# A change to a kernel

A Trainium2 kernel in raw Bass. Each change is traced through the code before it is run; then its result is given, and at the end why.

## The inputs

From the reference program:

~~~python
D_MODEL = 1024
BATCH = 1
SEQ = 512
DEPTH = 2
N_MIXERS = 2
ALPHA = (2 * DEPTH) ** 0.25
BETA = (8 * DEPTH) ** -0.25
LN_EPS = 1e-5
N_A = (DEPTH + 1) // 2
N_B = DEPTH // 2
D_FF = 2816
ML_HEADS = 4
ML_DQK = D_MODEL // (2 * ML_HEADS)
ML_DV = D_MODEL // ML_HEADS
ML_QK = ML_HEADS * ML_DQK
ML_PROJ = 2 * ML_QK + 2 * D_MODEL + 4 * ML_HEADS
CHUNK = 64
HEAD_DIM = 64
N_Q_HEADS = D_MODEL // HEAD_DIM
N_KV_HEADS = 4
GROUP = N_Q_HEADS // N_KV_HEADS
WINDOW = 128
BLOCK = 128
AT_PROJ = (N_Q_HEADS + 2 * N_KV_HEADS) * HEAD_DIM
MASK_VALUE = -1e30
HG_HEADS = 4
HG_DIM = 128
HG_WIDTH = HG_HEADS * HG_DIM
HG_CHUNK = 64
NSA_HEADS = 8
NSA_KV_HEADS = 2
NSA_GROUP = NSA_HEADS // NSA_KV_HEADS
NSA_DIM = 64
NSA_WIDTH = NSA_HEADS * NSA_DIM
NSA_KV_WIDTH = NSA_KV_HEADS * NSA_DIM
CMP_LEN = 32
CMP_STRIDE = 16
CMP_HIDDEN = 256
SLC_LEN = 64
SLC_TOP = 16
SLC_QBLOCK = 32
WINDOW_2 = 512
SWA_QBLOCK = 128
N_BRANCH = 3
MIX_WIDTH = HG_WIDTH + NSA_WIDTH
ROPE_THETA = 10000.0
def setup_inputs(seed=0):
    out = dict(first_inputs(seed))
    for name, value in second_inputs(seed + 1).items():
        if name != "x":
            out[name + "_2"] = value
    return out
def setup_inputs(seed=0):
    import zlib
    import numpy as np
    out = dict(_drawn_inputs(seed))
    spreads = {}
    factors = {'ml_norm_g': 8.0,
     'at_sink': 8.0,
     'hg_lb_logits_2': 8.0,
     'q_gain_2': 7.082,
     'k_gain_2': 7.718,
     'cmp_pe_k_2': 7.852}
    for name, (base, spread) in spreads.items():
        noise = np.random.default_rng([zlib.crc32(name.encode()), seed]).standard_normal(out[name].shape)
        drawn = base * np.exp(spread * noise) if base else spread * noise
        out[name] = __import__('jax').numpy.asarray(drawn.astype(out[name].dtype))
    for name, factor in factors.items():
        out[name] = (out[name] * factor).astype(out[name].dtype)
    return out
~~~

## The kernel

This version passes the check below. Parts that the changes do not touch are left out, as marked.

~~~python
from contextlib import ExitStack
import numpy as np
import concourse.bass as bass
from concourse import mybir
P = 128
T = 512
D = 1024
KD = D // P
FF = 2816
KF = FF // P
ALPHA = 4 ** 0.25
LN_EPS = 1e-5
RMS_EPS = 1e-6
NEG = -1e30
UT = 8
NRAW = 4
NW = 4
# ... lines 18 to 23 stand in the diff
PRE = 6
POST = 14
PAIRS = (POST - PRE) // 2
OUT_ORDER = (1, 5, 2, 6, 3, 7, 4)
HAND = ("A11", "S1", "A12", "S2", "S4", "S3", "A22")
REST = {"S1": 5, "S2": 6, "S4": 7}
QUARTER = {"A11": (0, 0), "A12": (1, 0), "S3": (0, 1), "A22": (1, 1)}
PRODUCTS = {1: ("A11", "B11", 0, True), 2: ("A12", "B21", 0, False), 3: ("S4", "B22", 2, False), 4: ("A22", "T4", 1, False),
            5: ("S1", "T1", 2, True), 6: ("S2", "T2", 1, False), 7: ("S3", "T3", 1, False)}
FORM_AT = {"A11": (0, 0), "A12": (0, 1), "S1": (1, 0), "S2": (1, 1), "S4": (2, 0), "A22": (2, 1), "S3": (3, None)}
ALU = mybir.AluOpType
ACT = mybir.ActivationFunctionType
AX = mybir.AxisListType.X
F32 = mybir.dt.float32
F32R = mybir.dt.float32r
U32 = mybir.dt.uint32
ADD, SUB, MULT, MAX, MIN = ALU.add, ALU.subtract, ALU.mult, ALU.max, ALU.min
EXP, SQUARE, SQRT, COPY, IDENT, SILU, SIGM, LN, ABS, TANH = (
    ACT.Exp, ACT.Square, ACT.Sqrt, ACT.Copy, ACT.Identity, ACT.Silu, ACT.Sigmoid, ACT.Ln, ACT.Abs, ACT.Tanh)
# ... lines 43 to 45 left out
V_SINK = 16
# ... lines 47 to 83 left out
    at, spans = 0, {}
# ... lines 85 to 89 left out
class Tally:
# ... lines 91 to 97 left out
    def up(self, name, *key, by=1):
        self.n[name] = self.n.get(name, 0) + by
        self.value[name, key] = self.n[name]
        return self.sem(name), by
    def also(self, name, *key):
        self.value[name, key] = self.n[name]
    def at(self, name, *key):
        return self.sem(name), self.value[name, key] if self.known else 1
# ... lines 106 to 112 left out
def f32(ap):
    return ap.bitcast(F32)
# ... lines 115 to 124 left out
class Chip:
    def __init__(self, nc, ctx, xin, xtin, wst, vec, row, tab, mats_in, gain, out):
        self.nc, self.xin, self.xtin, self.wst, self.vec, self.row, self.tab = nc, xin, xtin, wst, vec, row, tab
        self.mats_in, self.gain, self.out = mats_in, gain, out
        self.tally = Tally(lambda name: ctx.enter_context(nc.semaphore(name)))
        self.up, self.at, self.also = self.tally.up, self.tally.at, self.tally.also
        sb = self.sb = lambda name, shape, dt=F32, scope=ctx: scope.enter_context(nc.sbuf_tensor(name, shape, dt))
        self.ps = ctx.enter_context(nc.psum_tensor("ps", [P, 8, 512], F32))
        self.raw = [sb(f"raw{i}", [P, UT * P]) for i in range(NRAW)]
        self.whi = [sb(f"whi{i}", [P, UT * P], F32R) for i in range(NW)]
        self.wlo = [sb(f"wlo{i}", [P, UT * P], F32R) for i in range(NW)]
        self.xr = sb("xr", [P, 4, D])
        sb("pad0", [P, 48])
        self.xx = sb("xx", [P, 2 * KD * T], F32R)
        self.xh, self.xl = [self.xx[:, i * KD * T:(i + 1) * KD * T].rearrange("p (k t) -> p k t", t=T) for i in range(2)]
# ... lines 140 to 143 left out
        self.tmps = sb("tmp", [P, 5, T])
        self.tmp = [self.tmps[:, i, :] for i in range(5)]
# ... lines 146 to 148 left out
        self.source, self.sevens, self.freed, self.read, self.aside = [], [], {}, {}, {}
    def begin(self):
        self.tally.n = {}
        self.nhi = self.nlo = 0
    def bank(self, i):
        return self.ps[:, i, :]
    def col(self, c, n=1):
        return self.vc[:, c:c + n]
    def tabs(self, first, last=None):
        return self.tab[:, SPANS[first][0]:sum(SPANS[last or first])]
    def slot(self, u):
        return (u + 2 * FIRST7 * sum(u >= v for v in self.sevens)) % NW
    def hi(self, a, upto):
        while self.nhi <= min(upto, len(self.source) - 1):
            u = self.nhi
            self.one_hi(a, u)
            self.nhi += 1
    def one_hi(self, a, u):
        a.wait_ge(*self.at(f"raw{u % NRAW}", u))
        if u >= NW:
            a.wait_ge(*self.at(*self.freed.get(u, ("gemm", "unit", u - NW))))
        a.activation(self.whi[self.slot(u)][:, :], self.raw[u % NRAW][:, :], COPY).then_inc(*self.up("whi", u))
    def lo(self, v, upto):
        while self.nlo <= min(upto, len(self.source) - 1):
            u = self.nlo
            self.one_lo(v, u)
            self.nlo += 1
    def one_lo(self, v, u):
        v.wait_ge(*self.at("whi", u))
        v.tensor_tensor(self.wlo[self.slot(u)][:, :], self.raw[u % NRAW][:, :], f32(self.whi[self.slot(u)][:, :]), SUB).then_inc(*self.up("wlo", u))
    def fetch(self, s, u):
        into = self.raw[u % NRAW][:, :]
        if u in self.aside:
            into, event = self.aside[u]
            s.wait_ge(*self.at(*event))
        elif u >= NRAW:
            s.wait_ge(*self.at(*self.read.get(u - NRAW, ("wlo", u - NRAW))))
        s.dma_start(into, self.wst[self.source[u], :, :]).then_inc(*self.up(f"raw{u % NRAW}", u, by=16))
    def stored(self, h, i):
        return self.rows[:, i // 2, T * (i % 2):T * (i % 2) + T] if h else self.tmp[i]
    def w(self, u, j, n=1):
        return self.whi[self.slot(u)][:, j * P:(j + n) * P], self.wlo[self.slot(u)][:, j * P:(j + n) * P]
# ... lines 191 to 195 left out
    def halves(self, t, out, u, j, k, first, last):
        for b in range(2):
            sl = slice(b * HT, b * HT + HT)
            ins = self.three(t, out[:, sl], u, j, self.xh[:, k, sl], self.xl[:, k, sl], first and b == 0, last and b == 1)
        return ins
    def wide(self, t, out, u, k, i):
        sl = slice(i * P, i * P + P)
        wh, wl = self.w(u + k // 2, 4 * (k % 2), 4)
        t.matmul(out, self.xh[:, k, sl], wh, start=k == 0, stop=False)
        t.matmul(out, self.xh[:, k, sl], wl, start=False, stop=False)
        return t.matmul(out, self.xl[:, k, sl], wh, start=False, stop=k == KD - 1)
    def project(self, t, u, b, ks):
        if 0 in ks:
            t.wait_ge(*self.at("wlo", u))
        for k in ks:
            ins = self.halves(t, self.bank(b), u, k, k, k == 0, k == KD - 1)
            if k == KD - 1:
                ins.then_inc(*self.up("gemm", "unit", u))
# ... lines 214 to 254 stand in the diff
    def __init__(self, c, n, kind, by, first, row=None, then=None):
        self.c, self.n, self.kind, self.by, self.row, self.then = c, n, kind, by, row, then
        self.banks = (first, 4 - first)
    def start(self, u0, k):
        self.u0, self.k = u0, k
        self.end = u0 + k
        return self
    def bank(self, h, i):
        return self.c.bank(self.banks[h] + i)
    def turned(self, i, h):
        return self.c.bank(self.banks[0] + (2 * (i % 2) + h if self.kind else i))
    def source(self, i, h):
        z = self.c.z[i % 2] if self.kind == "rms" else self.c.xr[:, i, :]
        return z[:, 4 * P * h:4 * P * h + 4 * P]
# ... lines 269 to 274 left out
    def rows_s(self, s, done):
# ... lines 276 to 280 left out
        for j in range({"ln": 2, "rms": 1, None: 0}[self.kind]):
            r = self.row + 6 * j
            s.dma_start(c.rows[:, j, :], c.row[r:r + 1, :].broadcast_to([P, D])).then_inc(*c.up("rows", n, by=16))
    def tile_t(self, t, h, k, i, act):
# ... lines 285 to 291 left out
        ins = t.matmul(b, xl[:, sl], wh, start=False, stop=k == self.k - 1)
        if k == self.k - 1:
            ins.then_inc(*c.up("gemm", "out", self.n, h, i))
        elif k % 2 and i == 3:
            ins.then_inc(*c.up("gemm", "unit", u))
        if k % 2 and i == 3:
            c.also("gemm", "unit", u)
    def tensor(self, t, act, ready, between=None):
        c, K = self.c, self.k
        for h in range(2):
            whole = K if h == 0 else K - 2 * LAST
            for k in range(whole):
                if k % 2 == 0:
                    t.wait_ge(*c.at("wlo", self.unit(h, k)))
# ... lines 306 to 314 left out
        for i in range(4):
            for k in range(K - 2 * LAST, K):
                if i == 0 and k % 2 == 0:
                    t.wait_ge(*c.at("wlo", self.unit(1, k)))
# ... lines 319 to 328 left out
    def turn_t(self, t, i, h):
# ... lines 330 to 344 left out
        b, x = self.turned(i, h), self.source(i, h)
# ... lines 346 to 351 left out
    def lead_t(self, t, u0, banks):
        c, n = self.c, self.n
        for i in range(2):
            sl = slice(2 * i * P, 2 * i * P + 2 * P)
            t.wait_ge(*c.at("xl", n + 1, 2 * i + 1, 1))
            for m in range(4):
                if i == 0:
                    t.wait_ge(*c.at("wlo", u0 + m))
                for k in range(KD):
                    ins = c.three(t, banks[m][:, sl], u0 + m, k, c.xh[:, k, sl], c.xl[:, k, sl], k == 0, k == KD - 1)
                if i:
                    ins.then_inc(*c.up("gemm", "unit", u0 + m))
# ... lines 364 to 366 left out
    def lead_wide_t(self, t, u0, banks):
        c, n = self.c, self.n
        for part in range(2):
            t.wait_ge(*c.at("xl", n + 1, 2 * part + 1, 1))
            for k in range(KD):
                if part == 0 and k % 2 == 0:
                    t.wait_ge(*c.at("wlo", u0 + k // 2))
                for i in (2 * part, 2 * part + 1):
                    ins = c.wide(t, banks[i], u0, k, i)
                if part and k % 2:
                    ins.then_inc(*c.up("gemm", "unit", u0 + k // 2))
# ... lines 378 to 380 left out
    def add_v(self, v, h, i):
        c, n = self.c, self.n
        x, st = c.xr[:, i, 4 * P * h:4 * P * h + 4 * P], c.st[:, i, :]
        v.wait_ge(*c.at("gemm", "out", n, h, i))
        if n == 0 and h == i == 0:
            v.wait_ge(*c.at("xrin"))
        v.scalar_tensor_tensor(out=x, in0=self.bank(h, i), scalar=self.by, in1=x, op0=MULT, op1=ADD).then_inc(*c.up("res", n, h, i))
# ... lines 388 to 496 left out
    def square_a(self, a, h, i):
# ... lines 498 to 504 left out
        a.activation(c.tmp[4], x, SQUARE, accum_out=st[:, 2 * h:2 * h + 1]).then_inc(*c.up("nsq", n, h, i))
    def root_a(self, a, i):
# ... lines 507 to 515 left out
        a.activation(st[:, 14:15], st[:, 13:14], SQRT, bias=c.col(V_EPS)).then_inc(*c.up("nsd", n, i))
    def again_a(self, a, i):
        c, n = self.c, self.n
        x, st = c.xr[:, i, :], c.st[:, i, :]
        for h in range(2):
# ... lines 521 to 523 left out
            a.activation(c.tmp[4], x[:, 4 * P * h:4 * P * h + 4 * P], SQUARE, accum_out=st[:, 16 + h:17 + h]).then_inc(*c.up("nsq", n, h, i))
        a.wait_ge(*c.at("nsq", n, 1, i))
        a.activation(st[:, 18:19], st[:, 16:17], IDENT, bias=c.col(V_EPS + 1), scale=1.0 / D).then_inc(*c.up("nsq", n, "mean", i))
# ... lines 527 to 614 left out
class Ffn:
    units = 2 * KF + KF + 2
    def __init__(self, c, s, u0, before, nm, hf, hr, tz, zf, es, fb):
        self.c, self.s, self.u0, self.before = c, s, u0, before
# ... lines 619 to 638 left out
    def bank(self, j, i):
        if j >= 2:
            return self.c.bank(4 + (2 * j + i) % 4)
        return self.c.bank(2 * j + i + (self.before.banks[1] if self.before else 0))
# ... lines 643 to 650 left out
        at = HK * (j % 2 if half is None else half)
# ... lines 652 to 663 left out
    def raw(self, j, i):
        return self.c.raw[(self.u0 + 2 * j + i) % NRAW]
    def sources(self, row):
        out = row + 2 * KF
        piece = [[out + h * KF // 2 + (PRE + PAIRS * kh) // 2 + b for b in range(2)] for kh, h in ((0, 0), (0, 1), (1, 0), (1, 1))]
# ... lines 669 to 674 left out
    def hh(self, k):
        slot = k if k < PRE else (k - POST + PRE if k < POST + 4 else k - POST - 4)
# ... lines 677 to 746 left out
    def rows_t(self, t, h, k, i, first=False, last=False, event=None):
# ... lines 748 to 753 left out
        ins = t.matmul(b, hl[:, sl], wh, start=False, stop=last, skip_group_check=added)
        if event:
            ins.then_inc(*c.up("gemm", *event))
    def out_half_t(self, t, n, f, b, p):
# ... lines 758 to 767 left out
        if b:
            self.c.also("prod", self.s, "made", n, p)
# ... lines 770 to 792 left out
    def out_t(self, t):
        c, s, nm = self.c, self.s, self.nm
        n = nm.n
        for h in range(2):
            for k in range(PRE):
                u = self.unit_of(h, k)
                if k % 2 == 0:
                    t.wait_ge(*c.at("wlo", u))
# ... lines 801 to 811 left out
                if last:
                    c.also("gemm", "unit", u)
        self.seven_out_t(t)
        for k in range(POST, KF):
            u, last = self.unit_of(0, k), k == KF - 1
            if k % 2 == 0:
                t.wait_ge(*c.at("wlo", u))
# ... lines 819 to 821 left out
            if last:
                c.also("gemm", "unit", u)
        for i in range(4):
            if i % 2 == 0:
                t.wait_ge(*c.at("g2", s, "out", i // 2))
            for k in range(POST, KF):
                u, last = self.unit_of(1, k), k == KF - 1
                if i == 0 and k % 2 == 0:
                    t.wait_ge(*c.at("wlo", u))
# ... lines 831 to 838 left out
                        nm.turn_t(t, i - 1, 1)
                if (i, k) == (1, KF - 2) and not nm.kind:
                    nm.turn_t(t, 0, 1)
                self.rows_t(t, 1, k, i, False, last, ("out", n, 1, i) if last else ("unit", u) if k % 2 and i == 3 else None)
                if last and i == 3:
                    c.also("gemm", "unit", u)
        if not nm.kind:
            nm.turn_t(t, 3, 1)
    def tensor(self, t):
        c, s, u0 = self.c, self.s, self.u0
        for j in range(FIRST7):
            u = u0 + 2 * j
            if j < 2 and self.before:
                if j == 0:
# ... lines 853 to 864 stand in the diff
                    if k == 0:
                        t.wait_ge(*c.at("wlo", u + i))
                        if j >= 2:
                            t.wait_ge(*(c.at("gated", s, j - 2) if i else c.at("silu", s, j - 2)))
                    ins = c.halves(t, self.bank(j, i), u + i, k, k, k == 0, k == KD - 1)
                    if k == KD - 1:
                        ins.then_inc(*c.up("gemm", "unit", u + i))
        for j in range(FIRST7, KF):
            self.seven_t(t, j)
        self.out_t(t)
    def high_a(self, a, j, r):
        c, s = self.c, self.s
        if j == FIRST7 or r == 3 and j == FIRST7 + 1:
            a.wait_ge(*c.at("gemm", "unit", self.u0 + 2 * FIRST7 - NW + r))
        else:
            a.wait_ge(*c.at("prod", s, j - 2 if r == 3 else j - 1, (2, 6, 4, 7)[r]))
        whi = c.whi[self.tile(r)]
        if r == 0:
            u = self.u0 + 2 * j
            a.wait_ge(*c.at(f"raw{u % NRAW}", u))
            out, x = whi[:, :], self.raw(j, 0)[:, :]
        elif r == 1:
            a.wait_ge(*c.at("sum", s, j, 2))
            out, x = whi[:, :], self.es[:, 0:2, :].rearrange("p a n -> p (a n)")
        elif r == 2:
            a.wait_ge(*c.at("fbin", s, j))
            a.wait_ge(*c.at("sum", s, j, 4))
            out, x = whi[:, :], self.fb[:, :]
# ... lines 893 to 900 left out
    def silu_a(self, a, j):
        c, s = self.c, self.s
        if j < FIRST7:
            a.wait_ge(*c.at("gemm", "unit", self.u0 + 2 * j))
# ... lines 905 to 908 left out
        a.activation(c.tmp[2 + j % 2], self.bank(j, 0) if j < FIRST7 else self.both(j, 0), SILU).then_inc(*c.up("silu", s, j))
    def split_a(self, a, *ks):
        c, s = self.c, self.s
        for k in ks:
# ... lines 913 to 916 left out
            else:
                a.wait_ge(*c.at("gemm", "part", self.nm.n, 1, 3))
            a.wait_ge(*c.at("gated", s, k))
            a.activation(self.hh(k), self.hf[:, k, :], COPY).then_inc(*c.up("hh", s, k))
    def split_v(self, v, *ks):
        c, s = self.c, self.s
        for k in ks:
            v.wait_ge(*c.at("hh", s, k))
            v.tensor_tensor(self.hl(k), self.hf[:, k, :], f32(self.hh(k)), SUB).then_inc(*c.up("hl", s, k))
# ... lines 926 to 930 left out
    def hand_sum_v(self, v, name):
# ... lines 932 to 943 left out
        else:
            v.wait_ge(*c.at("sum", s, "hand", "S2"))
            ins = v.scalar_tensor_tensor(out=out, in0=self.hand_raw("S2"), scalar=-1.0, in1=a12, op0=MULT, op1=SUB)
        ins.then_inc(*c.up("sum", s, "hand", name))
    def hand_low_v(self, v, *names):
        c, s = self.c, self.s
        for name in names:
# ... lines 951 to 953 left out
            v.tensor_tensor(lo, self.hand_raw(name), f32(hi), SUB).then_inc(*c.up("flo", s, "hand", name))
    def out_sum_v(self, v, n, b):
# ... lines 956 to 958 left out
        if n == 1:
            for event in (("flo", s, KF - 1, 1), ("sum", s, KF - 1, 4)) if b else (("flo", s, KF - 1, 2),):
                v.wait_ge(*c.at(*event))
            for i in (u, u + 2):
                v.wait_ge(*c.at(f"raw{i % NRAW}", i))
            ins = v.tensor_tensor(x, w12, w11, SUB)
        elif n == 2:
            v.wait_ge(*c.at("flo", s, "out", 2 + b))
            v.wait_ge(*c.at(f"raw{(u + 6) % NRAW}", u + 6))
            ins = v.tensor_tensor(x, w22, x, SUB)
        elif n == 3:
            v.wait_ge(*c.at(f"raw{(u + 8) % NRAW}", u + 8))
            ins = v.tensor_tensor(x, x, w22, SUB)
        else:
            v.wait_ge(*c.at("sum", s, "out", 2, b))
            v.wait_ge(*c.at("flo", s, "out", 4 + b))
            ins = v.tensor_tensor(w21, w21, x, SUB)
        ins.then_inc(*c.up("sum", s, "out", n, b))
    def out_hi_a(self, a, *fs):
        c, s = self.c, self.s
        for f in fs:
            g, b = f // 2, f % 2
            a.wait_ge(*(c.at("gemm", "unit", self.s0 - NW + f) if f < NW else c.at("prod", s, "used", OUT_ORDER[(f - NW) // 2], b)))
            if g in (1, 3, 5, 6):
                a.wait_ge(*c.at("sum", s, "out", {1: 1, 3: 2, 5: 3, 6: 4}[g], b))
            else:
                u = self.s0 + {0: 0, 2: 4, 4: 6}[g] + b
                a.wait_ge(*c.at(f"raw{u % NRAW}", u))
            a.activation(self.out_form(f)[0][:, :], self.out_from(f), COPY).then_inc(*c.up("fhi", s, "out", f))
    def out_lo_v(self, v, *fs):
        c, s = self.c, self.s
        for f in fs:
            hi, lo = self.out_form(f)
            v.wait_ge(*c.at("fhi", s, "out", f))
            v.tensor_tensor(lo[:, :], self.out_from(f), f32(hi[:, :]), SUB).then_inc(*c.up("flo", s, "out", f))
    def part_v(self, v, h, i):
        c, nm = self.c, self.nm
        v.wait_ge(*c.at("gemm", "part", nm.n, h, i))
# ... lines 997 to 999 left out
        v.scalar_tensor_tensor(out=x, in0=nm.bank(h, i), scalar=nm.by, in1=x, op0=MULT, op1=ADD).then_inc(*c.up("part", nm.n, h, i))
    def out_seed_a(self, a, p):
        c, s = self.c, self.s
        a.wait_ge(*c.at("prod", s, "made", 1, p))
        a.wait_ge(*c.at("part", self.nm.n, 0, 2 * p + 1))
        a.activation(self.abe(p, 1), self.abe(p, 0), COPY, scale=-1.0).then_inc(*c.up("seed", s, "out", p))
    def out_e5_a(self, a, p):
        c, s = self.c, self.s
        a.wait_ge(*c.at("prod", s, "made", 5, p))
        a.wait_ge(*c.at("gated", s, KF - 2 + p))
        a.activation(c.tmp[2 + p], self.abe(p, 2), COPY).then_inc(*c.up("e5", s, "out", p))
    def out_u2c_a(self, a, p):
        c, s = self.c, self.s
        a.wait_ge(*c.at("prod", s, "made", 6, p))
        a.wait_ge(*c.at("g2", s, KF - 2 + p))
        a.wait_ge(*c.at("u2", s, KF - 2 + p))
        a.activation(c.tmp[p], self.abe(p, 1), COPY).then_inc(*c.up("u2c", s, "out", p))
    def out_g2_v(self, v, p):
        c, s = self.c, self.s
        v.wait_ge(*c.at("prod", s, "made", 3, p))
        v.wait_ge(*c.at("u2c", s, "out", p))
        v.scalar_tensor_tensor(out=self.abe(p, 2), in0=c.tmp[p], scalar=-1.0, in1=self.abe(p, 2), op0=MULT, op1=SUB).then_inc(
            *c.up("g2", s, "out", p))
    def out_u2_v(self, v, p):
        c, s = self.c, self.s
        v.wait_ge(*c.at("prod", s, "made", 7, p))
        v.wait_ge(*c.at("e5", s, "out", p))
        v.wait_ge(*c.at("part", self.nm.n, 1, 2 * p + 1))
        v.tensor_tensor(self.abe(p, 3), self.abe(p, 1), c.tmp[2 + p], ADD).then_inc(*c.up("u2", s, "out", p))
# ... lines 1029 to 1060 left out
        c.nhi = self.s0 + 10
# ... lines 1062 to 1112 left out
        c.nlo = self.s0 + 10
# ... lines 1114 to 1121 left out
    def scalar(self, a):
# ... lines 1123 to 1134 left out
        for j in range(FIRST7, KF):
# ... lines 1136 to 1148 left out
            a.activation(c.tmp[j % 2][:, HT:T], self.acc(j, 2), COPY).then_inc(*c.up("e5", s, j))
# ... lines 1150 to 1154 left out
            a.activation(c.tmp[j % 2][:, 0:HT], self.acc(j, 1), COPY).then_inc(*c.up("u2c", s, j))
# ... lines 1156 to 1164 left out
    def low_v(self, v, j, r):
        c, s = self.c, self.s
        hi, lo = c.whi[self.tile(r)], c.wlo[self.tile(r)]
# ... lines 1168 to 1176 left out
        v.tensor_tensor(lo, x, f32(hi), SUB).then_inc(*c.up("flo", s, j, r))
    def sum_v(self, v, j, n):
# ... lines 1179 to 1181 left out
        if n == 1:
            if j > FIRST7:
                v.wait_ge(*c.at("flo", s, j - 1, 1))
            v.wait_ge(*c.at(f"raw{(u + 1) % NRAW}", u + 1))
            ins = v.tensor_tensor(s1, w1, w2, ADD)
        elif n == 2:
# ... lines 1188 to 1190 left out
            v.wait_ge(*c.at(f"raw{u % NRAW}", u))
# ... lines 1192 to 1202 left out
    def gate_v(self, v, j):
        c, s = self.c, self.s
        v.wait_ge(*c.at("silu", s, j))
        if j < FIRST7:
            v.wait_ge(*c.at("gemm", "unit", self.u0 + 2 * j + 1))
        else:
            v.wait_ge(*c.at("prod", s, j, 4))
        v.tensor_tensor(self.hf[:, j, :], c.tmp[2 + j % 2], self.bank(j, 1) if j < FIRST7 else self.both(j, 1), MULT).then_inc(*c.up("gated", s, j))
    def u2_v(self, v, j):
# ... lines 1212 to 1214 left out
        v.tensor_tensor(self.acc(j, 1, 1), self.acc(j, 1), c.tmp[j % 2][:, HT:T], ADD).then_inc(*c.up("u2", s, j))
    def g2_v(self, v, j):
# ... lines 1217 to 1219 left out
        v.scalar_tensor_tensor(out=self.acc(j, 0, 1), in0=c.tmp[j % 2][:, 0:HT], scalar=-1.0, in1=self.acc(j, 2), op0=MULT,
                               op1=SUB).then_inc(*c.up("g2", s, j))
# ... lines 1222 to 1224 left out
    def t_v(self, v, q, out, x, y):
        c, s = self.c, self.s
        v.tensor_tensor(self.scratch(out), self.scratch(x), self.scratch(y), SUB).then_inc(*c.up("tsum", s, q))
    def tl_v(self, v, q):
        c, s = self.c, self.s
        hi, lo = self.moving(f"T{q}")
        v.wait_ge(*c.at("th", s, q))
        v.tensor_tensor(lo, self.scratch({1: 1, 2: 4, 3: 0, 4: 3}[q]), f32(hi), SUB).then_inc(*c.up("tl", s, q))
    def vector(self, v):
        c, s, u0 = self.c, self.s, self.u0
        c.lo(v, u0 + 3)
        v.wait_ge(*(c.at("xl", self.before.n + 1, 3, 1) if self.before else c.at("xl", "first", KD - 1)))
# ... lines 1237 to 1299 left out
    def more(self, s, unit):
# ... lines 1301 to 1305 left out
        s.dma_start(self.fb[:, HK:2 * HK], self.c.wst[self.c.source[self.u0 + 2 * j + 1], :, HK:2 * HK]).then_inc(*self.c.up("fbin", self.s, j, by=16))
# ... lines 1307 to 1322 left out
class Mlstm:
# ... lines 1324 to 1327 left out
        self.c, self.u0, self.before = c, u0, before
# ... lines 1329 to 1338 left out
        self.att, self.em = sb("at", [P, 256]), sb("em", [P, 256])
# ... lines 1340 to 1344 left out
        self.unit, self.first, u, chunk = {}, {}, u0, 0
# ... lines 1346 to 1355 left out
        self.slot = {name: p for p, name in enumerate(self.slots)}
# ... lines 1357 to 1375 left out
        for h, at in enumerate((50, 70, 93)):
# ... lines 1377 to 1390 left out
    def tensor(self, t):
        c = self.c
        up, at = c.up, c.at
        for kind, *a in self.steps:
            if kind == "mm":
# ... lines 1396 to 1406 left out
                if q % 4 == 0:
                    t.wait_ge(*at("wlo", u + q // 4))
# ... lines 1409 to 1419 left out
                if q % 4 == 3:
                    ins.then_inc(*up("gemm", "unit", u + q // 4))
# ... lines 1422 to 1427 left out
            elif kind == "S":
                h, i = a
                if i == 0:
                    for x in "qk":
                        t.wait_ge(*at("mev", self.slot[f"{x}{h}"]))
# ... lines 1433 to 1437 left out
            elif kind == "PV":
                h, j = a
                p, b = self.p[h % 2], 4 + 2 * (j % 2)
                if j == 0:
                    t.wait_ge(*at("mp", h, 3))
                    t.wait_ge(*at("mev", self.slot[f"v{h}"], 1))
# ... lines 1444 to 1471 left out
    def scalar(self, a_):
        c, a = self.c, a_
        up, at = c.up, c.at
        g, f, e1, e2 = c.tmp[0:4]
        for kind, *x in self.steps:
# ... lines 1477 to 1480 left out
            elif kind == "evac":
                p, = x
                name, u = self.slots[p], self.unit[p]
                if self.two(p):
                    h = int(name[1])
                    for i in range(2):
                        b = c.bank(self.banks[p][i]).rearrange("p (a n) -> p a n", n=256)
                        a.wait_ge(*(at("gemm", "unit", u + 1) if i else at("mhalf", p)))
# ... lines 1489 to 1495 left out
                a.wait_ge(*at("gemm", "unit", u))
                if name == "g":
                    a.activation(g, b, IDENT, bias=c.col(V_GB)).then_inc(*up("mev", p))
# ... lines 1499 to 1539 left out
            elif kind == "rs":
                h, = x
                a.wait_ge(*at("mmv", h, 3))
                a.activation(self.sd[:, h % 2, :, :], self.mv[:, h % 2, :, 1:2], SQRT, bias=c.col(V_EPS + 2), scale=4.0).then_inc(*up("msd", h))
            elif kind == "store":
                k, = x
                a.wait_ge(*at("mhT", k))
                a.activation(c.xh[:, k, :], c.bank(4 + k % 4), COPY, scale=c.col(V_MNG + k)).then_inc(*up("xh", "m", k))
    def vector(self, v):
        c = self.c
        up, at = c.up, c.at
        g, f, e1, e2 = c.tmp[0:4]
        for kind, *x in self.steps:
# ... lines 1553 to 1565 left out
            elif kind == "gD":
                v.wait_ge(*at("mg", "ln"))
                v.memset(e2[0:64, :], 1.0).then_inc(*up("mf", "ones"))
                v.scalar_tensor_tensor(out=f[0:64, :], in0=f[0:64, :], scalar=0.0, in1=e1[0:64, :], op0=MIN, op1=SUB).then_inc(*up("mf", "logf"))
# ... lines 1570 to 1573 left out
                v.tensor_tensor(self.fx, g[0:64, :], e1[0:64, :], SUB).then_inc(*up("mf", "fx"))
# ... lines 1575 to 1580 left out
                v.tensor_tensor(self.nm, self.nM, e1[0:64, :], SUB).then_inc(*up("mrows"))
# ... lines 1582 to 1615 left out
            elif kind == "gt":
                h, = x
                for j in range(4):
                    og = self.og[:, j, h, :]
                    v.wait_ge(*at("mev", self.slot[f"o{h}"], j // 2))
                    v.wait_ge(*at("mhn", h, j))
                    v.scalar_tensor_tensor(out=og, in0=og, scalar=1.0, in1=self.hh[h % 2][:, j, :], op0=ADD, op1=MULT).then_inc(*up("mgt", h, j))
            elif kind == "store":
                k, = x
                v.wait_ge(*at("xh", "m", k))
                v.scalar_tensor_tensor(out=c.xl[:, k, :], in0=c.bank(4 + k % 4), scalar=c.col(V_MNG + k), in1=f32(c.xh[:, k, :]),
                                       op0=MULT, op1=SUB).then_inc(*up("xl", "m", k))
    def gpsimd(self, g):
        c = self.c
        up, at = c.up, c.at
        for kind, *x in self.steps:
# ... lines 1632 to 1639 left out
            elif kind == "hn":
                h, = x
                g.wait_ge(*at("mrs", h))
                for j in range(4):
                    hh = self.hh[h % 2][:, j, :]
                    g.tensor_scalar(hh, hh, self.mv[:, h % 2, j, 0:1], self.sd[:, h % 2, j, :], SUB, MULT).then_inc(*up("mhn", h, j))
    def tables(self, s, after):
        c = self.c
        s.wait_ge(*c.at(*after))
        s.dma_start(self.tb[:, :], c.tabs("mle", "mge")).then_inc(*c.up("mtb", by=16))
    def more(self, s, unit):
        c = self.c
        for h, n in enumerate((10, 11, 15, 19)):
            if unit != self.u0 + n:
                continue
            if h == 0:
                s.wait_ge(*c.at("mrows"))
                s.dma_start(self.bounds, self.nM).then_inc(*c.up("mbounds", by=16))
# ... lines 1658 to 1660 left out
            for d in range(2):
                row = self.bounds[32 * d + h:32 * d + h + 1, :]
                s.dma_start(self.nb[h % 2][d][:, :], row.broadcast_to([P, T])).then_inc(*c.up(f"mbc{h % 2}", h, by=16))
class Window:
# ... lines 1665 to 1676 left out
        self.c, self.u0, self.before = c, u0, before
# ... lines 1678 to 1688 left out
        self.nsink = sb("ns", [P, 16])
        self.top, self.sums, self.es = (sb(x, [P, 2, 4, 2]) for x in ("nm", "su", "es"))
        self.unit, self.first, u, chunk = {}, {}, u0, 0
# ... lines 1692 to 1700 left out
    def bank(self, p):
        return p if p < 4 else p % 2
    def order(self):
        slot = {name: p for p, name in enumerate(self.slots)}
# ... lines 1705 to 1732 left out
    def step_t(self, t, kind, *a):
        c = self.c
        up, at = c.up, c.at
        if kind == "mm":
# ... lines 1737 to 1750 left out
            if q % 4 == 0:
                t.wait_ge(*at("wlo", u + q // 4))
            wh, wl = c.w(u + q // 4, 2 * (q % 4), 2)
            for i in range(4):
# ... lines 1755 to 1758 left out
                ins = t.matmul(o, c.xl[:, q, sl], wh, start=False, stop=q == KD - 1 and i % 2 == 1)
                if q == KD - 1 and i == 1:
                    ins.then_inc(*up("whalf"))
            if q % 4 == 3:
                ins.then_inc(*up("gemm", "unit", u + q // 4))
# ... lines 1764 to 1814 left out
    def scalar(self, a):
        c = self.c
        up, at = c.up, c.at
        for kind, *y in self.all():
# ... lines 1819 to 1822 left out
            elif kind == "evac":
                p, = y
                name, u = self.slots[p], self.unit[p]
                if name == "v":
                    for i in range(2):
                        a.wait_ge(*(at("gemm", "unit", u + 1) if i else at("whalf")))
                        a.activation(self.vt[:, 2 * i:2 * i + 2, :], c.bank(i).rearrange("p (a n) -> p a n", n=256), COPY).then_inc(*up("wev", p, i))
                    continue
                a.wait_ge(*at("gemm", "unit", u))
# ... lines 1832 to 1859 left out
            elif kind == "rt":
# ... lines 1861 to 1864 left out
                a.activation(c.tmp[x % 2], c.bank(self.held(x)[1]), COPY).then_inc(*up("wrr", x))
# ... lines 1866 to 1869 left out
            elif kind == "ahead":
                c.hi(a, self.u0 + y[0])
    def vector(self, v):
        c = self.c
        up, at = c.up, c.at
        begun = []
        for kind, *y in self.all():
            if kind in ("mm", "S"):
                while begun:
                    self.low_v(v, begun.pop(0))
            if kind == "evac" and self.slots[y[0]] != "v":
                begun.append(y[0])
            if kind == "mm":
                u = self.unit_begins(*y)
                if u is not None:
                    c.lo(v, u + AHEAD)
                if y == [3, 0]:
                    v.wait_ge(*at("wtb"))
                    v.tensor_scalar(self.nsink[:, :], c.col(V_SINK, 16), -1.0, 1.0, MULT, MULT).then_inc(*up("wns"))
            elif kind == "S":
                m, = y
                x, i = divmod(m, 4)
                j0, j1 = self.near(i)
                w, d0 = (j1 - j0 + 1) * P, (j0 - i + 1) * P
                if m == 0:
                    v.wait_ge(*at("wns"))
                if i == 0:
                    v.wait_ge(*at("wbias", x))
                    if x >= 2:
                        v.wait_ge(*at("wex", x - 2))
                v.wait_ge(*at("wqk", m))
                for g in range(2):
                    if m >= 2:
                        v.wait_ge(*at("wexp", m - 2, g))
                    v.tensor_tensor_reduce(out=self.sx[m % 2][:, g, 0:w], in0=c.bank(4 + g)[:, 0:w], in1=self.bias[:, 2 * (x % 2) + g, d0:d0 + w], scale=-1.0,
                                           scalar=self.nsink[:, 2 * x + g:2 * x + g + 1], op0=ADD, op1=MIN,
                                           accum_out=self.top[:, x % 2, i, g:g + 1]).then_inc(*up("wmax", m, g))
            elif kind == "es":
                x, = y
                v.wait_ge(*at("wmax", 4 * x + 3, 1))
                if x >= 2:
                    v.wait_ge(*at("winv", x - 2, "sum"))
                v.tensor_tensor(self.es[:, x % 2, :, :], self.top[:, x % 2, :, :], over(c.col(V_SINK + 2 * x, 2), 4), ADD).then_inc(*up("wes", x))
# ... lines 1913 to 1920 left out
            elif kind == "o":
# ... lines 1922 to 1924 left out
                v.tensor_tensor(self.res[:, x, :], c.bank(self.held(x)[0]), c.tmp[x % 2], MULT).then_inc(*up("wo", x))
            elif kind == "store":
                x, = y
                v.wait_ge(*at("xh", "w", x))
                v.tensor_tensor(c.xl[:, x, :], self.res[:, x, :], f32(c.xh[:, x, :]), SUB).then_inc(*up("xl", "w", x))
            elif kind == "ahead":
                c.lo(v, self.u0 + y[0])
    def low_v(self, v, p):
        c, name = self.c, self.slots[p]
        v.wait_ge(*c.at("wev", p))
        if name[0] == "k":
            ins = v.tensor_tensor(self.kl[:, p, :], c.bank(self.bank(p)), f32(self.k[:, p, :]), SUB)
        else:
            x = int(name[1])
            ins = v.scalar_tensor_tensor(out=self.ql[:, x, :], in0=c.bank(self.bank(p)), scalar=0.125, in1=f32(self.q[:, x, :]), op0=MULT, op1=SUB)
# ... lines 1940 to 1942 left out
        up, at = c.up, c.at
# ... lines 1944 to 1963 left out
    def more(self, s, unit):
        pass
    def tables(self, s, after):
        c = self.c
        s.wait_ge(*c.at(*after))
        s.dma_start(self.dist[:, :], c.tabs("dist")).then_inc(*c.up("wtb", by=16))
# ... lines 1970 to 1976 left out
class Nsa:
# ... lines 1978 to 2004 left out
    units = 35 + KD
    halves = (0, 1, 2, 4, 8, 16, 32, 64)
    decay_at = {1: 0, 2: 512, 4: 768, 8: 896, 16: 960, 32: 992, 64: 1008, 128: 1016}
    def __init__(self, c, l, u0, before, after, scope):
        self.c, self.l, self.u0, self.before, self.after = c, l, u0, before, after
        early = ExitStack()
# ... lines 2011 to 2029 left out
        self.trig, self.gain = sb("ntr", [P, 2, 4, 64], F32, early), sb("nga", [P, 2, 4, 64], F32, early)
        self.ctrig = sb("nct", [64, 2, 64], F32, early)
        self.rq, self.rk, self.rc = sb("nrq", [P, 2, 4, 64], F32, early), sb("nrk", [P, 2, 4, 2, 64], F32, early), sb("nrc", [64, 2, 64], F32, early)
        early.close()
# ... lines 2034 to 2036 left out
        self.slot = {name: p for p, name in enumerate(self.slots)}
        self.steps = self.order()
        self.unit, u = {}, u0
# ... lines 2040 to 2055 left out
        at = {}
# ... lines 2057 to 2105 left out
    def tables(self, s, after):
        c, l = self.c, self.l
        s.wait_ge(*c.at(*after))
        s.dma_start(self.gain[:, :, :, :], c.gain[l].rearrange("p (a b n) -> p a b n", a=2, b=4)).then_inc(*c.up("ngain", l, by=16))
        s.dma_start(self.trig[:, :, :, :], c.tabs("cost", "sint").rearrange("p (a b n) -> p a b n", a=2, b=4)).then_inc(*c.up("ngain", l, by=16))
        s.dma_start(self.ctrig[:, :, :], c.tabs("cosc", "sinc")[0:64, :].rearrange("p (a n) -> p a n", a=2)).then_inc(*c.up("ngain", l, by=16))
        s.dma_start(self.mats[:, :, :], c.mats_in[l].rearrange("c p n -> p c n")).then_inc(*c.up("nmats", l, by=16))
        s.dma_start(self.htb[:, :], c.tabs("near")).then_inc(*c.up("nhtb", l, by=16))
        s.dma_start(self.tb[:, :], c.tabs("seen", "cone")).then_inc(*c.up("ntb", l, by=16))
# ... lines 2115 to 2132 left out
        for b, before in self.banks.get(("hz", h), ()):
# ... lines 2134 to 2146 left out
    def tensor(self, t):
        c, l = self.c, self.l
        up, at = c.up, c.at
        for step in self.steps:
# ... lines 2151 to 2156 left out
            if kind == "mm":
# ... lines 2158 to 2162 left out
                elif name == "Q":
                    if q % 4 == 0:
                        t.wait_ge(*at("wlo", u))
                    for i in (2 * (q % 2), 2 * (q % 2) + 1):
                        ins = self.quarter_t(t, c.bank(banks[i]), u, q, i)
                    if q % 4 == 3:
                        ins.then_inc(*up("gemm", "unit", u))
                elif len(banks) == 2:
                    if q % 4 == 0:
                        t.wait_ge(*at("wlo", u))
# ... lines 2173 to 2184 left out
                    if q % 4 == 3:
                        ins.then_inc(*up("gemm", "unit", u))
                elif name[0] == "H":
                    if q == 0:
                        t.wait_ge(*at("nxx", l, int(name[1])))
                    t.wait_ge(*at("wlo", u))
# ... lines 2191 to 2196 left out
                    ins.then_inc(*up("gemm", "unit", u))
# ... lines 2198 to 2206 left out
            elif kind == "h1":
                ch, = a
                t.wait_ge(*at("nevd", l, self.slot[f"H{ch}"]))
# ... lines 2210 to 2223 left out
            elif kind == "turn":
                t.wait_ge(*at("nev", l, self.slot["gt"]))
# ... lines 2226 to 2228 left out
            elif kind == "lv":
                h, m = a
                half, b = self.halves[m], c.bank(self.ring[step])
                if m == 0:
                    t.wait_ge(*at("nevd", l, self.slot[f"hq{h}"]))
# ... lines 2234 to 2256 left out
            elif kind == "val":
# ... lines 2258 to 2260 left out
                for i in range(2):
                    t.wait_ge(*at("nbk", l, h, i))
                    t.wait_ge(*at("nevd" if i else "nev", l, self.slot["HIa" if h < 2 else "HIb"], i))
# ... lines 2264 to 2322 left out
    def scalar(self, a):
        c, l = self.c, self.l
        up, at = c.up, c.at
# ... lines 2326 to 2328 left out
        for step in self.steps:
# ... lines 2330 to 2336 left out
            elif kind == "evac":
# ... lines 2338 to 2342 left out
                if name[:2] in ("HI", "HG"):
# ... lines 2344 to 2350 left out
                    for i in range(2):
                        if i:
                            a.wait_ge(*at("gemm", "unit", last))
                        a.activation(self.kq[h % 2][:, T * i:T * i + T], c.bank(self.banks_of[name][i]), SILU).then_inc(*up("nev", l, p, i))
                    continue
                a.wait_ge(*at("gemm", "unit", last))
# ... lines 2357 to 2371 left out
            elif kind == "hs":
# ... lines 2373 to 2375 left out
                a.wait_ge(*at("gemm", "unit", self.final(name)))
# ... lines 2377 to 2380 left out
                a.activation(c.tmp[(0, 4)[i % 2]][:, 0:n], b[:, 0:n], SQUARE).then_inc(*up("nsq", l, name, i))
# ... lines 2382 to 2397 left out
            elif kind == "cmp":
                ch, = x
                a.wait_ge(*at("nxa", l, ch))
                if ch:
                    a.wait_ge(*at("gemm", "unit", self.final("H0")))
# ... lines 2403 to 2427 left out
            elif kind == "val":
# ... lines 2429 to 2437 left out
                a.activation(c.tmp[4], b, SQUARE).then_inc(*up("hsq", l, h))
# ... lines 2439 to 2472 left out
            elif kind == "cp":
# ... lines 2474 to 2476 left out
                a.activation(c.tmp[2], c.bank(7), COPY).then_inc(*up("ncc", l, i))
            elif kind == "rt":
# ... lines 2479 to 2481 left out
                a.activation(c.tmp[3], c.bank(7), COPY).then_inc(*up("nrr", l, n))
            elif kind == "store":
                k, = x
                if k == 0:
                    a.wait_ge(*at("gemm", "unit", self.final("HGb")))
# ... lines 2487 to 2493 left out
    def vector(self, v):
        c, l = self.c, self.l
        up, at = c.up, c.at
# ... lines 2497 to 2501 left out
        v.tensor_tensor(cs[2], l1, cs[0], SUB).then_inc(*up("nlb", l, "d"))
# ... lines 2503 to 2518 left out
        v.tensor_tensor(cs[6], cs[4 + l], cs[4], SUB).then_inc(*up("nlb", l, "lb"))
# ... lines 2520 to 2523 left out
        for step in self.steps:
# ... lines 2525 to 2549 left out
            elif kind == "evac" and self.slots[x[0]][:2] == "HI":
                p, = x
                half = 2 * P * (self.slots[p][2] == "b")
                v.wait_ge(*at("gemm", "unit", self.final(self.slots[p])))
# ... lines 2554 to 2592 left out
            elif kind == "val":
                h, = x
                v.wait_ge(*at("hsq", l, h))
                v.tensor_reduce(self.ss[:, 4 * h:4 * h + 4], blocks(c.tmp[4]), AX, ADD).then_inc(*up("nss", l, h))
# ... lines 2597 to 2617 left out
            elif kind == "ca":
                ch, = x
                v.wait_ge(*at("nmats", l))
                v.wait_ge(*at("nev", l, self.slot["ckcv"[2 * ch:2 * ch + 2]]))
# ... lines 2622 to 2632 left out
            elif kind == "cmp":
                ch, = x
                v.wait_ge(*at("nxh", l, ch))
                v.tensor_tensor(self.xxl[:, :, :], self.xx, f32(self.xxh[:, :, :]), SUB).then_inc(*up("nxx", l, ch))
# ... lines 2637 to 2657 left out
            elif kind == "o":
# ... lines 2659 to 2663 left out
                v.tensor_tensor(c.tmp[n % 2], c.bank(4), c.tmp[3], MULT).then_inc(*up("no", l, n))
# ... lines 2665 to 2682 left out
    def level(self, v, h, m):
        c, l = self.c, self.l
        up, at = c.up, c.at
# ... lines 2686 to 2691 left out
        else:
            o = self.decay_at[half]
            both = kq[:, 0:2 * (T + half)].rearrange("p (a n) -> p a n", a=2)[:, :, 0:T].rearrange("p a (j r) -> p a j r", r=2 * half)[:, :, :, 0:half]
            by = d[:, o:o + T // half].rearrange("p (j a) -> p a j", a=2)[:, ::-1, :][:, :, :, None].broadcast_to([P, 2, T // (2 * half), half])
# ... lines 2696 to 2698 left out
            v.tensor_tensor(both, both, by, MULT).then_inc(*up("nup", l, h, m))
# ... lines 2700 to 2733 left out
        up, at = c.up, c.at
# ... lines 2735 to 2755 left out
        lo, hi = slice(0, 32), slice(32, 64)
# ... lines 2757 to 2763 left out
        up, at = c.up, c.at
# ... lines 2765 to 2791 left out
        up, at = c.up, c.at
# ... lines 2793 to 2832 left out
        u, n, ffns, nm, rows, tables, after = 0, 0, 0, None, {}, {}, None
# ... lines 2834 to 3004 left out
    for q, at in enumerate((0, 64, 32, 96)):
# ... lines 3006 to 3052 left out
~~~

## The check

Each version is built for the chip and then run in the instruction-level simulator with its race detector on. The run must end, and the outputs must be finite and agree with the reference within bounds. A version can fail by a data race, a semaphore race, a deadlock, NaN or inf, wrong values, a read of memory that it has not written, or a refusal by the build. The simulator fills memory that was never written with NaN and refuses most reads of bytes that still belong to an earlier tile. The race detector takes semaphore waits and drains, with what follows from them, as order. Queue order serves between TensorE's matmuls and transposes, except in the row-tile case below; on another engine it does not order a compute instruction's write after an earlier compute instruction's read, whatever the distance. It also counts as data races, when nothing orders them, two engines on one PSUM bank and 32-partition quadrant, reads included; two matmuls from different row tiles of one tiling mode into one bank and quadrant; and two Pool instructions in which different Q7 cores both read or both write the same 16 partitions, the cores being counted from each operand's start partition. A wait on an engine's compute instruction covers its earlier compute instructions. Most reads of SBUF or PSUM bytes last written under another tensor's name are refused, padding included.

## Change 1, to the kernel above

~~~diff
--- before.py
+++ after.py
@@ -18,6 +18,7 @@
 AHEAD = 2
 LAST = 4
 FIRST7 = 3
+WARM = 5
 HT = T // 2
 LINE = 16
 HK = KD // 2 * P
@@ -214,41 +215,62 @@
 class Start:
     def __init__(self, c):
         self.c, self.xt = c, c.xr[:, :, :].rearrange("p i (a t) -> p (i a) t", t=T)
+    def piece(self, tile, h):
+        return tile[:, T * h:T * h + T]
     def sync(self, s):
         c = self.c
         xs = c.xtin.rearrange("(k p) t -> p k t", p=P)
-        c.fetch(s, 0)
-        for i in range(4):
-            if i == 3:
-                c.fetch(s, 1)
-            s.dma_start(self.xt[:, 2 * i:2 * i + 2, :], xs[:, 2 * i:2 * i + 2, :]).then_inc(*c.up(f"xin{i}", by=16))
+        for h in range(2):
+            for u in range(2):
+                s.dma_start(self.piece(c.raw[u], h), self.piece(c.wst[c.source[u], :, :], h)).then_inc(*c.up(f"raw{u}", *((u,) if h else (u, 0)), by=16))
+            for k in ((0, 1, 2) if h == 0 else (4, 6)):
+                n = 1 if k < 2 else 2
+                s.dma_start(self.xt[:, k:k + n, :], xs[:, k:k + n, :]).then_inc(*c.up(f"xin{k}", by=16))
         c.fetch(s, 2)
         s.dma_start(c.vc[:, :], c.vec).then_inc(*c.up("vcin", by=16))
         c.fetch(s, 3)
         s.dma_start(c.res[:, :], c.tabs("ident")).then_inc(*c.up("resin", by=16))
         s.wait_ge(*c.at("xl", "first", KD - 1))
         s.dma_start(c.xr[:, :, :], c.xin.rearrange("(i p) d -> p i d", p=P)).then_inc(*c.up("xrin", by=16))
+    def half_a(self, a, h):
+        c = self.c
+        for u in range(2):
+            key = (u,) if h else (u, 0)
+            a.wait_ge(*c.at(f"raw{u}", *key))
+            a.activation(self.piece(c.whi[c.slot(u)], h), self.piece(c.raw[u], h), COPY).then_inc(*c.up("whi", *key))
+    def half_v(self, v, h):
+        c = self.c
+        for u in range(2):
+            key, hi = (u,) if h else (u, 0), self.piece(c.whi[c.slot(u)], h)
+            v.wait_ge(*c.at("whi", *key))
+            v.tensor_tensor(self.piece(c.wlo[c.slot(u)], h), self.piece(c.raw[u], h), f32(hi), SUB).then_inc(*c.up("wlo", *key))
     def scalar(self, a):
         c = self.c
-        c.hi(a, 0)
+        self.half_a(a, 0)
         for k in range(KD):
-            if k % 2 == 0:
-                a.wait_ge(*c.at(f"xin{k // 2}"))
+            if k == 4:
+                self.half_a(a, 1)
+            if k in (0, 1, 2, 4, 6):
+                a.wait_ge(*c.at(f"xin{k}"))
             a.activation(c.xh[:, k, :], self.xt[:, k, :], COPY).then_inc(*c.up("xh", "first", k))
-            if k == 5:
-                c.hi(a, 1)
+        c.nhi = 2
         a.wait_ge(*c.at("vcin"))
     def vector(self, v):
         c = self.c
-        c.lo(v, 0)
+        v.memset(c.tmp[2], 0.0).then_inc(*c.up("zero"))
+        self.half_v(v, 0)
         for k in range(KD):
+            if k == 4:
+                self.half_v(v, 1)
             v.wait_ge(*c.at("xh", "first", k))
             v.tensor_tensor(c.xl[:, k, :], self.xt[:, k, :], f32(c.xh[:, k, :]), SUB).then_inc(*c.up("xl", "first", k))
-            if k == 5:
-                c.lo(v, 1)
+        c.nlo = 2
         v.wait_ge(*c.at("vcin"))
     def tensor(self, t):
-        pass
+        c, zero = self.c, self.c.tmp[2][:, 0:HT]
+        t.wait_ge(*c.at("zero"))
+        for i in range(WARM):
+            t.matmul(c.bank(7)[:, 0:HT], zero[:, 0:P], zero, start=True, stop=True)
     def gpsimd(self, g):
         g.wait_ge(*self.c.at("vcin"))
 class Norm:
@@ -853,12 +875,14 @@
                     self.before.lead_t(t, u, [self.bank(m // 2, m % 2) for m in range(4)])
                 continue
             if j == 0:
-                for i in range(2):
-                    t.wait_ge(*c.at("wlo", u + i))
-                    for k in range(KD):
+                for k in range(KD):
+                    for i in range(2):
+                        if k % 4 == 0:
+                            t.wait_ge(*c.at("wlo", *((u + i,) if k else (u + i, 0))))
                         t.wait_ge(*c.at("xl", "first", k))
                         ins = c.halves(t, self.bank(j, i), u + i, k, k, k == 0, k == KD - 1)
-                    ins.then_inc(*c.up("gemm", "unit", u + i))
+                        if k == KD - 1:
+                            ins.then_inc(*c.up("gemm", "unit", u + i))
                 continue
             for k in range(KD):
                 for i in range(2):
~~~

### Trace

1. The hunks in order.
 - Constants: `WARM = 5`.
 - `Start.piece`: a 512-column half of a `[P, 1024]` tile.
 - `Start.sync`: units 0 and 1 load as two half DMAs each into `raw[0]`, `raw[1]` on semaphores `raw0`, `raw1`. The input arrives in five DMAs on `xin0`, `xin1`, `xin2`, `xin4`, `xin6`.
 - `half_a`, `half_v`: half-width splits into `whi[0..1]`, `wlo[0..1]`, with events `whi`, `wlo` under keys `(u, 0)` and `(u,)`.
 - `scalar`, `vector`: the halves replace `c.hi` and `c.lo`, and `nhi`, `nlo` are set to 2. A memset of `tmp[2]` raises `zero`.
 - `tensor`: five matmuls of zeros into `bank(7)[:, 0:256]`.
 - `Ffn.tensor`, j == 0 without `before`: the k loop moves outside, with `wlo` waits at k = 0 and 4.

2. Constants and shapes. UT·P = 8·128 = 1024, so h = 0 covers columns 0:512 and h = 1 covers 512:1024. `w(u, j)` takes columns j·128, so k = 0..3 read half 0 and k = 4..7 read half 1. The waits at `k % 4 == 0` fall exactly at k = 0, key `(u, 0)`, and k = 4, key `(u,)`. Shapes agree.

3. Input coverage. For h = 0 the tiles are k = 0 (n = 1), 1 (n = 1), 2 (n = 2, tiles 2 and 3). For h = 1 they are 4 (tiles 4, 5) and 6 (tiles 6, 7). Scalar waits at k in (0, 1, 2, 4, 6), one semaphore per DMA. Tile 3 is covered by the wait at 2, tile 7 by the wait at 6. Every byte is written before its read.

4. Values of `whi` and `wlo`. Scalar raises `whi` at u = 0, 1 for h = 0 (values 1, 2) and after k = 3 for h = 1 (values 3, 4). Vector raises `wlo` the same way. Can the tensor's wait for `(0, 0)`, value 1, be met by a wrong increment? All increments come from one engine in its order, so 1 is the first. Later `one_hi(2)` takes value 5 through the same `up`, and `at("wlo", 0)` gives 3, the finished unit. This count is sound.

5. Deadlock. Vector's `half_v(1)` waits for `whi` 3 and 4, which scalar raises after `xh` 3. Scalar's `half_a(1)` needs only DMA. Vector has done `xl` 0..3 by then. Tensor at k = 4 waits for `wlo` 3 or 4, then `xl` 4, neither of which waits on tensor. Sync issues all of these DMAs with no wait on compute. No cycle shows.

6. The `raw` semaphores. The lines are `s.dma_start(self.piece(c.raw[u], h), ...).then_inc(*c.up(f"raw{u}", *((u,) if h else (u, 0)), by=16))`. For u = 0 the first DMA takes `raw0` to 16 under key `(0, 0)`, and the second takes it to 32 under key `(0,)`. Between them sync issues `raw1` half 0 and three input DMAs, and no `wait_ge` at all. So both DMAs on `raw0` can be in flight at once.
 `half_a(a, 0)` runs `a.wait_ge(*c.at("raw0", 0, 0))`, that is `raw0 >= 16`. Which increments can meet it? The +16 of half 0 can, but so can that of half 1, or a mixture of both. The Trainium skill's DMA page states that completion is not FIFO per issuing engine, and that two DMAs in flight sharing one semaphore let an intermediate wait pass before the earlier one has landed. Does the distance of four DMAs order them? It does not: the same page gives only the completion semaphore as an order, and the issuing queue waits on none.

7. Is the same arrangement closed elsewhere by a wait? In `fetch`, for u >= 4, `raw{u % NRAW}` is shared by u and u − 4, but `s.wait_ge(*self.at(*self.read.get(u - NRAW, ("wlo", u - NRAW))))` precedes the DMA (or, for a unit set aside, an event of its own). That chain goes through a reader that had already waited on the earlier count, so at most one is pending. The new halves have no such line: sync's next wait is `xl` `"first"` KD − 1, after every load. The `ngain` DMAs share a semaphore under one key, and `at` gives the key's last value, so a wait through that key wants the whole sum. The new code instead waits for the partial value 16. The suspicion stands for `raw0` and equally for `raw1`. The wait for 32 in `half_a(a, 1)` is safe, because it needs both DMAs.

8. The warm-up matmuls. `v.memset(c.tmp[2], 0.0)` precedes `zero`, and tensor waits for it; stationary `[128, 128]` and moving `[128, 256]` are both F32 in SBUF, and the output of 256 fp32 columns is 1 KiB, inside one bank. Each has `start=True`, and no reader uses the results. The next writers of bank 7 are TensorE matmuls, in queue order, on the same full row tile. `tmp[2]` is next written in `silu_a` for j = 0 after `at("gemm", "unit", u0)`, a later tensor instruction, which covers the warm-up reads.

9. The reordered j == 0 loop. `bank(0, 0)` and `bank(0, 1)` are banks 0 and 1, so the two open groups share no zero region; `first` is k == 0 for each. `gemm unit` u then u + 1 are raised at k = 7 in the old order. Sound.

10. The overwrite of `xr` by `xin` still waits for `xl` 7, which follows all reads of `xt` on scalar and vector. That place holds.

11. Weighing. Shapes, the warm-up and the loop order hold. The fault met first is at the start of the kernel: `raw0 >= 16` may be satisfied by either of two unordered DMA increments, on every schedule as the code is written. The missing data order into the activation's read of `raw[0]` follows from that ambiguity, so a data race is the secondary form; values could even come out right in a simulated order. The forecast is a semaphore race on `raw0`, with `raw1` the same.

Verdict before the run: it fails with a semaphore race (chance of passing: 10 in 100).

### Result

The version failed with a semaphore race.

~~~text
SemaphoreRace: Activation (I-34732) waits for semaphore $186 s_raw0 >= 16, which can be met by SP (I-52) (incremented it to 16) and also by SP (I-57) (incremented it to 32): on hardware the wait may pass after either.
~~~

## Trying a fix

Step 6 found it: Activation's wait for $186 `s_raw0 >= 16` can be met by SP I-52 (to 16) or I-57 (to 32). `raw1` has the same slip. First halves need another semaphore; `xrin` serves, as its own load follows `xl` `"first"`, adding none to a limited supply.

~~~diff
--- before.py
+++ after.py
@@ -223,5 +223,5 @@
         for h in range(2):
             for u in range(2):
-                s.dma_start(self.piece(c.raw[u], h), self.piece(c.wst[c.source[u], :, :], h)).then_inc(*c.up(f"raw{u}", *((u,) if h else (u, 0)), by=16))
+                s.dma_start(self.piece(c.raw[u], h), self.piece(c.wst[c.source[u], :, :], h)).then_inc(*c.up(*((f"raw{u}", u) if h else ("xrin", "raw")), by=16))
             for k in ((0, 1, 2) if h == 0 else (4, 6)):
                 n = 1 if k < 2 else 2
@@ -237,5 +237,5 @@
         for u in range(2):
             key = (u,) if h else (u, 0)
-            a.wait_ge(*c.at(f"raw{u}", *key))
+            a.wait_ge(*c.at(*((f"raw{u}", u) if h else ("xrin", "raw"))))
             a.activation(self.piece(c.whi[c.slot(u)], h), self.piece(c.raw[u], h), COPY).then_inc(*c.up("whi", *key))
     def half_v(self, v, h):
~~~

Both first halves raise `xrin`, and scalar waits for their full sum, 32. The `xr` load takes it to 48 only after `xl` 7, hence after that wait; readers of `xr` get 48 through `at`. Each second half is alone on `raw0` or `raw1` at 16. No semaphore is added. The risks are a left-out line that waits for `xrin` by a fixed count and a later fault that the first one hid; both look small. Chance of passing: 89 in 100.

The patched version passed the check.

The run confirms in the simulator that no wait there is ambiguous now; the patched version was not run on a chip. The patch cures the fault: scalar's first wait needs both increments it counts, and the third on `xrin` is ordered after that wait. It gives up one overlap: the split of unit 0's first half now also waits for unit 1's first half. No run tested the `raw1` part alone.

## Why change 1 failed

The deciding rule is in the Trainium skill's DMA page: an intermediate value of a semaphore that two DMAs in flight share does not tell which bytes have landed. Before the change each of units 0 and 1 came in one DMA, alone on its semaphore until `fetch` had waited for `wlo`.

A chip is exposed too: that page records stale data on trn2 from such sharing. Here `whi` could be split from columns of `raw` that have not landed (not run).

The trace in hindsight. Steps 6 and 7 decided it, and both hold: the partial wait for 16, and the contrast with `fetch`, where a reader's event comes first.

The message names only `raw0`; the printed lines make the same arrangement on `raw1`, as step 7 says. Step 8's claim that later writers of bank 7 are TensorE matmuls rests partly on left-out lines; the patched version leaves the warm-up as it was and passed in the simulator.

To carry over. When one load is split into several DMAs so that compute can start on the first part, check for each partial wait that every increment of its semaphore which it does not count is ordered after the wait or after the increments that it counts.
